# A change to a kernel

A Trainium2 kernel in raw Bass. Each change is traced through the code before it is run; then its result is given, and at the end why.

## The inputs

From the reference program:

~~~python
D_MODEL = 2048
BATCH = 1
SEQ = 256
DEPTH = 1
D_MIX = D_MODEL
D_RWKV = D_MIX // 2
RWKV_HEAD = 64
RWKV_HEADS = D_RWKV // RWKV_HEAD
D_POOL = D_MIX - D_RWKV
POOL_WINDOWS = (2, 4, 8, 16)
N_POOL_GROUPS = len(POOL_WINDOWS)
POOL_GROUP = D_POOL // N_POOL_GROUPS
DECAY_LORA = max(32, int(round(1.8 * D_RWKV ** 0.5 / 32)) * 32)
AAA_LORA = max(32, int(round(1.8 * D_RWKV ** 0.5 / 32)) * 32)
GATE_LORA = max(32, int(round(0.6 * D_RWKV ** 0.8 / 32)) * 32)
RWKV_SPLITS = (D_RWKV, 2 * D_RWKV, 3 * D_RWKV, 3 * D_RWKV + DECAY_LORA, 3 * D_RWKV + DECAY_LORA + AAA_LORA)
N_RWKV_COLS = 3 * D_RWKV + DECAY_LORA + AAA_LORA + GATE_LORA
D_IN = N_RWKV_COLS + D_POOL
D_FF = ((8 * D_MODEL // 3 + 255) // 256) * 256
CONV_WIDTH = 3
N_MOD = 6
RMS_EPS = 1e-6
GN_EPS = 64e-5
L2_EPS = 1e-12
D_CONV = D_MODEL // 2
N_HEADS = 16
N_KV_HEADS = 4
HEAD_DIM = 64
D_ATTN = N_HEADS * HEAD_DIM
D_KV = N_KV_HEADS * HEAD_DIM
WINDOW = 128
BLOCK = 128
ROPE_THETA = 10000.0
EPS = 1e-6
def setup_inputs(seed=0):
    out = dict(first_inputs(seed))
    for name, value in second_inputs(seed + 1).items():
        if name != "x":
            out[name + "_2"] = value
    return out
def setup_inputs(seed=0):
    import zlib
    import numpy as np
    out = dict(_drawn_inputs(seed))
    spreads = {}
    factors = {'a0': 3.887,
     'ln_x_w': 3.633,
     'ln_x_b': 8.0,
     'pool_b': 8.0,
     'conv_b': 7.147,
     'norm_mix_g_2': 2.962,
     'b_gate_2': 8.0,
     'sink_logits_2': 64.0,
     'norm_ffn_g_2': 14.03,
     'ffn_conv_b_2': 13.757,
     'norm_final_g_2': 7.875}
    for name, (base, spread) in spreads.items():
        noise = np.random.default_rng([zlib.crc32(name.encode()), seed]).standard_normal(out[name].shape)
        drawn = base * np.exp(spread * noise) if base else spread * noise
        out[name] = jnp.asarray(drawn.astype(out[name].dtype))
    for name, factor in factors.items():
        out[name] = (out[name] * factor).astype(out[name].dtype)
    return out
~~~

## The kernel

This version passes the check below. Parts that the changes do not touch are left out, as marked.

~~~python
from contextlib import ExitStack
import concourse.bass as bass
from concourse import mybir
ALU = mybir.AluOpType
ACT = mybir.ActivationFunctionType
AX = mybir.AxisListType
F32 = mybir.dt.float32
F32R = mybir.dt.float32r
P = 128
T = 256
DM = 2048
KT = DM // P
HEAD = 64
# ... lines 14 to 20 left out
CH = 64
CHUNK = 2048
HALF = CHUNK // 2
RING = 4
DKT = 15
NGROUP = 4
NQ = 16
NKV = 4
RMS_EPS = 1e-6
GN_EPS = 64e-5
L2_EPS = 1e-12
# ... lines 32 to 35 left out
SEGMENTS = 5
# ... lines 37 to 93 left out
N_CRES = 386
# ... lines 95 to 111 left out
    return HALF_STEPS.index(n) if n in HALF_STEPS else None
# ... lines 113 to 122 left out
FOUR_ORDER = {"wout": (0, 1, 2, 3, 8, 9, 10, 11, 12, 13, 14, 15, 4, 5, 6, 7), "up1": range(KT), "qkv": range(KT), "up2": range(KT)}
def blocks_program(nc, stream, x_in, param_in, lora_in, pool_w_in, pool_inv_in, res_in, wkv_in, att_in, out):
    with ExitStack() as ctx:
        def sb(name, shape, dt=F32):
            return ctx.enter_context(nc.sbuf_tensor(name, shape, dt))
        def sem(name):
            return ctx.enter_context(nc.semaphore(name))
# ... lines 130 to 134 left out
        x = sb("x", [P, KT, T])
        par = sb("par", [P, N_PARAM])
        res = sb("res", [P, N_CRES])
        mod = sb("mod", [P, 6, KT])
        gs = sb("gs", [P, 2, KT])
        om_mu = sb("om_mu", [P, 27])
        om_ka = sb("om_ka", [P, NR])
        pbs = sb("pbs", [P, NR])
# ... lines 143 to 149 stand in the diff
        joined = sb("joined", [P, 2, T])
        small = sb("small", [P, 32])
# ... lines 152 to 181 left out
        zmat = rec("zmat", [P, 8, CH])
# ... lines 183 to 193 left out
        t2 = rec("t2", [P, 2, T])
        dc = rec("dc", [P, 2, 4])
        cw = rec("cw", [P, N_CWKV])
        kk, bv, t1 = yb[:, 0:2], yb[:, 2:4], ft[:, :]
# ... lines 198 to 205 left out
        qkv = att("qkv", [P, 12, T])
# ... lines 207 to 213 left out
        prob = att("prob", [P, 2, 2, T])
        catt = att("catt", [P, N_CATT])
# ... lines 216 to 221 stand in the diff
        rms_eps = res[:, 384:385]
        gn_eps = res[:, 385:386]
        prodmask = cw[:, 0:256]
        eye = cw[:, 640:704]
        scanmask = cw[:, 704:960]
        cos, sin = catt[:, 0:256], catt[:, 256:512]
# ... lines 228 to 233 stand in the diff
        lora_loaded, wkv_loaded = sem("lora_loaded"), sem("wkv_loaded")
        pool_loaded, att_loaded = sem("pool_loaded"), sem("att_loaded")
        out_stored = sem("out_stored")
        hi_ready, lo_ready, half_used, tile_sum = sem("hi_ready"), sem("lo_ready"), sem("half_used"), sem("tile_sum")
        token_shifted, tapped, opened, gate_ready = sem("token_shifted"), sem("tapped"), sem("opened"), sem("gate_ready")
        ada_used, ada_copied, ada_turned, mod_ready = sem("ada_used"), sem("ada_copied"), sem("ada_turned"), sem("mod_ready")
        crep_ready, derived = sem("crep_ready"), sem("derived")
        sq_ready, ssq_ready, stat_ready, std_ready = sem("sq_ready"), sem("ssq_ready"), sem("stat_ready"), sem("std_ready")
        normed, ahi_ready, a_ready = sem("normed"), sem("ahi_ready"), sem("a_ready")
        xnew = sem("xnew")
        scaled, gated, silu_ready = sem("scaled"), sem("gated"), sem("silu_ready")
# ... lines 245 to 250 stand in the diff
        bonus_in, bonus_sum, bonus_added, prep_done = sem("bonus_in"), sem("bonus_sum"), sem("bonus_added"), sem("prep_done")
        products, products_masked, turned, tok_ready = sem("products"), sem("products_masked"), sem("turned"), sem("tok_ready")
        level_ready, level_z, level_zs, level_t, level_done = (
            sem("level_ready"), sem("level_z"), sem("level_zs"), sem("level_t"), sem("level_done"))
        wide_zero, widened, r_mm, r_ready, u_mm, u_ready = sem("wide_zero"), sem("widened"), sem("r_mm"), sem("r_ready"), sem("u_mm"), sem("u_ready")
        s_mm, s_ready, y_mm, y_ready = sem("s_mm"), sem("s_ready"), sem("y_mm"), sem("y_ready")
        mean_sum, centred, var_in, var_sum, gn_std, gn_out, mixed = (
            sem("mean_sum"), sem("centred"), sem("var_in"), sem("var_sum"), sem("gn_std"), sem("gn_out"), sem("mixed"))
        pool_z, pool_mm, pool_out = sem("pool_z"), sem("pool_mm"), sem("pool_out")
        rot_mm, roped, vt_mm, vt_ready = sem("rot_mm"), sem("roped"), sem("vt_mm"), sem("vt_ready")
        score_mm, masked, shifted, expd, divided = sem("score_mm"), sem("masked"), sem("shifted"), sem("expd"), sem("divided")
        av_mm, av_ready = sem("av_mm"), sem("av_ready")
        kk_half, kk_raw, normed_y, convolved = sem("kk_half"), sem("kk_raw"), sem("normed_y"), sem("convolved")
        yahi_ready, ya_ready, merged = sem("yahi_ready"), sem("ya_ready"), sem("merged")
        pt_mm, pt_ready, o_mm, oahi_ready, oa_ready = sem("pt_mm"), sem("pt_ready"), sem("o_mm"), sem("oahi_ready"), sem("oa_ready")
# ... lines 266 to 280 left out
        def pcol(name, n, count=1):
            return par[:, bass.ds(PCOL[name] + n, count)] if not isinstance(n, int) else par[:, PCOL[name] + n:PCOL[name] + n + count]
        def one(t, n):
            if isinstance(n, int):
                return t[:, n]
            return t[:, bass.ds(n, 1)].rearrange("p o n -> p (o n)")
        def col(t, n):
            return t[:, n:n + 1] if isinstance(n, int) else t[:, bass.ds(n, 1)]
        def flat(t):
            return t.rearrange("p a b -> p (a b)")
# ... lines 291 to 293 left out
        SUMS = ["x0", "x1", "x2", "x4", "x5"]
# ... lines 295 to 298 left out
            def link(ins):
                now["n"] += 1
                ins.then_inc(counter, 1)
                eng.wait_ge(counter, now["n"] + now["per"] * now["i"])
# ... lines 303 to 371 left out
        def _(pe):
# ... lines 373 to 376 left out
            def blocks_product(k, t, blocks, pair, starts, stops, ready=None):
                for n, (b, kt) in enumerate(blocks):
# ... lines 379 to 381 left out
                    last = n == len(blocks) - 1
# ... lines 383 to 409 left out
            def ada_chunk(r, n):
                kt = n % KT
# ... lines 412 to 414 left out
                src = raw[:, r % RING].rearrange("p k n -> p (k n)")
                for g in range(4):
                    mm = nc.tensor.matmul(ada[32 * g:32 * g + 32, :], crep[:, kt], src[:, 512 * g:512 * g + 512],
                                          start=kt == 0, stop=kt == KT - 1, tile_position=(0, 32 * g))
                mm.then_inc(ada_used, 1)
            def ada_turn(n):
                pe.wait_ge(ada_copied, n + 1)
                for b in range(4):
                    mm = nc.tensor.transpose(aux[:, b * P:(b + 1) * P], ada_row[:, b * P:(b + 1) * P], ident)
                mm.then_inc(ada_turned, 1)
# ... lines 425 to 440 stand in the diff
                for kt in range(KT):
                    ada_chunk(KT * v + kt, KT * v + kt)
                if v == 0:
                    ada_turn(0)
                else:
                    pe.wait_ge(mod_ready, 1)
# ... lines 447 to 452 stand in the diff
                if j >= 2:
                    pe.wait_ge(lora_out, 4 * (j - 2) + 4)
                for w, rows in enumerate((slice(0, LORA), slice(LORA, P))):
# ... lines 456 to 460 left out
            def lora_gate(j):
                pe.wait_ge(lora_out, 12 if j < 2 else 16)
                for p in range(2):
                    d = (2 * j + p) * P
                    dst = work[j % 4][:, p * T:(p + 1) * T]
# ... lines 466 to 469 left out
            def hold(signal, value):
                pe.wait_ge(signal, value)
                pe.sem_inc(pe_held, 1)
            def products_step(g):
                hold(prep_done, g + 1)
                for m in range(8):
                    q, p, hh = m // 4, m // 2 % 2, m % 2
                    rows = slice(64 * q, 64 * q + 64)
                    for e in range(2):
                        c = 2 * hh + e
                        for w in range(2):
                            dst = work[m // 2][64 * e:64 * e + 64, (m % 2) * 256 + w * 128:(m % 2) * 256 + w * 128 + 128]
                            mm = nc.tensor.matmul(dst, bk[rows, p, w, c * CH:(c + 1) * CH],
                                                  ar[rows, p, c].rearrange("p a t -> p (a t)"), start=True, stop=True,
                                                  tile_position=(64 * q, 64 * e))
                    if m % 2 == 1:
                        mm.then_inc(products, 1)
            def turn_step(g):
                pe.wait_ge(products_masked, 4 * g + 4)
                hold(token_shifted, LORA_CHUNKS + 6 + 6 * g)
                for n in range(12):
                    ph, w = n // 3, n % 3
                    p, hh = ph // 2, ph % 2
                    cols = slice(hh * P, hh * P + P)
                    src = vraw[:, p, cols] if w == 2 else bk[:, p, w, cols]
# ... lines 495 to 529 left out
            def av_step(g):
                hold(level_done, 6 * g + 1)
                for c in range(4):
                    e, heads = rows_of(c)
                    for m, p, q, ph in heads:
                        at = ((c // 2) * 4 + 2 * p + q) * CH
                        mm = nc.tensor.matmul(work[3][e:e + 64, at:at + CH], nb[e:e + 64, m, 2],
                                              tok[e:e + 64, ph, 2, 64 * q:64 * q + 64], start=True, stop=True,
                                              tile_position=(e, e))
                mm.then_inc(av_mm, 1)
            def r_step(g, c):
# ... lines 541 to 547 left out
            def u_step(g, c):
# ... lines 549 to 554 left out
                for m, p, q, ph in heads:
                    at = (2 * p + q) * CH
                    src = av[e:e + 64, 0, 2 * p + q] if c == 0 else rs[e:e + 64, 2 * p + q]
# ... lines 558 to 560 left out
            def s_step(g, c):
                hold(u_ready, 4 * g + c + 1)
                e, heads = rows_of(c)
                for keys, values, pair in ((1, None, 0), (0, us, 0), (1, None, 1), (0, us, 1)):
                    for m, p, q, ph in heads[2 * pair:2 * pair + 2]:
                        cols = slice(64 * q, 64 * q + 64)
# ... lines 567 to 570 left out
            def y_step(g, c):
# ... lines 572 to 577 left out
                for p in range(2):
# ... lines 579 to 581 left out
                    for values in (None, us):
                        for m, _, q, ph in heads[2 * p:2 * p + 2]:
                            rows = slice(64 * q, 64 * q + 64)
                            dst = work[3][rows, p * T + c * CH:p * T + (c + 1) * CH]
                            lhs = tok[e:e + 64, ph, 2, rows] if values is None else values[e:e + 64, 2 * p + q]
                            mm = nc.tensor.matmul(dst, lhs, nb[e:e + 64, m, 3 if values is None else 1],
                                                  start=values is None and c == 0, stop=values is not None,
                                                  tile_position=(e, 64 * q))
                mm.then_inc(y_mm, 1)
            def head_sum(src):
                return nc.tensor.matmul(aux[:, :], headones, flat(src[:, :]), start=True, stop=True)
            def mean_step(g):
                pe.wait_ge(y_ready, g + 1)
# ... lines 595 to 618 stand in the diff
                        12: (mean_step, ())}
                states = {(7, 1): 0, (9, 0): 1, (10, 1): 2}
                for part, steps in ((0, first), (1, then)):
# ... lines 622 to 624 left out
                    if part == 0 and n in between:
# ... lines 626 to 644 left out
            def opening():
                for n in range(16):
# ... lines 647 to 652 left out
                    if 5 <= n <= 8:
                        lora_gate(n - 5)
                    ada_chunk(ADA_PLACE[n], ADA0 + n)
                    if n == 6:
                        kk_step(0)
                    if n == 14:
                        bonus_step(0)
            def pool_step(j):
                pe.wait_ge(pool_z, j + 1)
                if j == 0:
# ... lines 663 to 670 left out
            def segment(s):
                last = s == SEGMENTS - 1
                for n in range(16):
                    steps = recurrence_step(n, s - 1)
                    for part in range(2):
                        for q in quarters(s, n, part):
                            quarter(s, q)
                        if part == 1 and n % 2 == 0 and not last:
                            for a in (n, n + 1):
                                ada_chunk(ADA_PLACE[KT * s + a], ADA0 + KT * s + a)
                        next(steps)
                    if n == 2:
                        pe.wait_ge(bonus_added, s)
                        ada_turn(s + 1)
                    if n == 7 and not last:
                        kk_step(s)
                    if n == 14 and not last:
                        bonus_step(s)
                    if 13 <= n and last:
# ... lines 690 to 711 left out
                with pe.Fori(0, 4) as i:
                    body(i)
# ... lines 714 to 725 stand in the diff
            loop("cvb", 12, 2, None)
            pe.wait_ge(att_loaded, 16)
            pe.wait_ge(tile_sum, FIRST_TILE["cvb"])
            for p in range(2):
                mm = nc.tensor.matmul(work[0][:, p * T:(p + 1) * T], rot, qkv[:, 8 + p], start=True, stop=True)
# ... lines 731 to 736 left out
            def attend(n, i, kv):
                j = 4 * kv + i
                if n == 0:
                    pe.wait_ge(roped, j + 2)
                    nc.tensor.matmul(work[0][:, 0:T], rot, one(qkv, 4 * kv + i), start=True, stop=True).then_inc(rot_mm, 1)
# ... lines 742 to 780 left out
            with pe.Fori(0, 4) as i:
                for n in range(8):
                    k = 2 * FIRST_CHUNK["ao"] + n
                    t = FIRST_TILE["ao"] + n
                    tile_wait(t, i, 8)
                    pair = ya2 if n % 2 == 0 else oa2
# ... lines 787 to 798 stand in the diff
            def cut_hi(k, i=0, dh=0, dr=0):
                if isinstance(i, int) and k + dh * i >= 2 * N_WEIGHT_CHUNKS:
# ... lines 801 to 808 left out
                cut_hi(2 * FIRST_CHUNK[phase] + n + 3, i, 2 * body, body if dr is None else dr)
            def done(phase, n, i, body):
# ... lines 811 to 817 stand in the diff
                    act.wait_ge(half_used, READ_BEFORE[fill])
                def four(i):
                    for q in range(4):
                        act.wait_ge(normed, 16 * (f if f == 0 else f - 1 if f < 4 else f - 2) + q + 1 + 4 * i)
                        if shift is None:
                            nc.scalar.activation(one(ahi, 4 * i + q), yb[:, q], ACT.Copy).then_inc(ahi_ready, 1)
                        else:
                            nc.scalar.activation(one(ahi, 4 * i + q), yb[:, q], ACT.Identity, bias=col(mod[:, shift], 4 * i + q))\
# ... lines 826 to 834 left out
            def square(name, ct, i, step, source):
# ... lines 836 to 838 left out
                nc.scalar.activation(ft[:, ct % 2], source, ACT.Square).then_inc(sq_ready, 1)
# ... lines 840 to 870 left out
            def lora_decay(j):
                act.wait_ge(lora_mm, j + 1)
                for w, (dst, bias) in enumerate(((mix, "w0"), (aa, "a0"))):
                    for p in range(2):
                        nc.scalar.activation(dst[:, 2 * j + p], work[2 * (j % 2) + w][:, p * T:(p + 1) * T], ACT.Sigmoid,
                                             bias=pcol(bias, 2 * j + p)).then_inc(lora_out, 1)
            def shifted_tile(s, m):
# ... lines 878 to 881 left out
                dst = (kraw, rraw, vraw)[m // 2][:, m % 2]
# ... lines 883 to 909 left out
            def variance_in(g):
                act.wait_ge(centred, g + 1)
# ... lines 912 to 918 stand in the diff
                    nc.scalar.activation(t2[:, p], t2[:, p], ACT.Identity, scale=pcol("ln_w", p + 2 * g), bias=pcol("ln_b", p + 2 * g))\
                        .then_inc(normed_y, 1)
            def decay_out(i):
                act.wait_ge(cumulated, i + 1)
                nc.scalar.activation(flat(ep[:]), flat(en[:]), ACT.Exp, scale=-EXP_HALF).then_inc(decays, 1)
                nc.scalar.activation(flat(ea[:]), flat(ea[:]), ACT.Exp, scale=-EXP_HALF).then_inc(decays, 1)
                act.wait_ge(decays, 2 + 3 * i)
                nc.scalar.activation(flat(en[:]), flat(en[:]), ACT.Exp, scale=EXP_HALF).then_inc(decays, 1)
            def square_keys(i):
                act.wait_ge(kk_raw, i + 1)
# ... lines 929 to 935 stand in the diff
                    return
# ... lines 937 to 939 left out
            def pool_outputs(j):
                act.wait_ge(pool_mm, j + 1)
                for d in range(2):
                    nc.scalar.activation(mix[:, NR + 2 * j + d], work[j % 3][:, d * T:(d + 1) * T], ACT.Identity,
                                         scale=pcol("pool_scale", 2 * j + d), bias=pbs[:, 2 * j + d:2 * j + d + 1])\
# ... lines 945 to 947 left out
            def segment(s):
                g, last = s - 1, s == SEGMENTS - 1
# ... lines 950 to 1021 left out
            def up(phase, conv, bias, tap, which):
                def tap_tile(j, i):
                    act.wait_ge(tile_sum, FIRST_TILE[phase] + j + 1 + 4 * i)
                    nc.scalar.activation(yb[:, j], joined[:, j % 2], ACT.Identity, scale=pcol(conv, 3 * j + tap + 12 * i),
                                         bias=pcol(bias, j + 4 * i)).then_inc(scaled, 1)
# ... lines 1027 to 1084 left out
            residual("wout", "x1", True)
            std("x1")
            fill_hi("h2", 3, "up1")
            up("up1", "conv_w", "conv_b", 2, 0)
# ... lines 1089 to 1095 stand in the diff
                lead("qkv", n, 0, 0)
            with act.Fori(0, 2) as i:
                for n in range(24):
                    lead("cvb", n, i, 12)
                    if n % 6 == 5:
                        act.wait_ge(opened, n // 6 + 1 + 4 * i)
                        nc.scalar.activation(one(yahi, n // 6 + 4 * i), ft[:, (n // 6) % 2], ACT.Copy).then_inc(yahi_ready, 1)
            act.wait_ge(vt_mm, 1)
            nc.scalar.activation(flat(vtok[:]), work[1][:, :], ACT.Copy).then_inc(vt_ready, 1)
            def attend(n, i, kv):
                j = 4 * kv + i
                if n == 2:
                    act.wait_ge(shifted, 2 * j + 1)
                    for e in range(2):
                        for b in range(2):
                            nc.scalar.activation(prob[:, e, b], prob[:, e, b], ACT.Exp, bias=small[:, 4 + 2 * e + b:5 + 2 * e + b],
                                                 accum_out=small[:, 12 + 2 * e + b:13 + 2 * e + b]).then_inc(expd, 1)
                    act.wait_ge(shifted, 2 * j + 2)
                    nc.scalar.activation(small[:, 8:12], small[:, 8:12], ACT.Exp).then_inc(expd, 1)
# ... lines 1115 to 1124 left out
            for kv in range(2):
                def body(i, kv=kv):
                    for n in range(8):
                        cut_hi(2 * FIRST_CHUNK["gates"] + 32 * kv + n + 3, i, 8, 4)
                        if n % 2 == 1:
                            j = 16 * kv + n // 2
                            act.wait_ge(tile_sum, FIRST_TILE["gates"] + j + 1 + 4 * i)
                            nc.scalar.activation(one(gates, j + 4 * i), one(gates, j + 4 * i), ACT.Sigmoid,
                                                 bias=pcol("b_gate", j + 4 * i)).then_inc(gate_ready, 1)
# ... lines 1134 to 1151 left out
            for q in range(1, 4, 2):
                act.wait_ge(xnew, KT + q + 1)
                act.dma_start(out[:, 4 * q:4 * q + 4], x[:, 4 * q:4 * q + 4]).then_inc(out_stored, 16)
        @block.vector
        def _(dve):
# ... lines 1157 to 1168 left out
            def join(dst, phase, j, i=0, per=0, four=False):
# ... lines 1170 to 1172 left out
                    dve.wait_ge(half_used, 2 * FIRST_CHUNK[phase] + (j + 1) * HALVES[phase] + HALVES[phase] * per * i)
                halves = tile_bank((phase, j) if four else FIRST_TILE[phase] + j).rearrange("p (h t) -> p t h", h=2)
# ... lines 1175 to 1188 stand in the diff
                    dve.wait_ge(ahi_ready, 16 * f + q + 1 + 4 * i)
                    nc.vector.scalar_tensor_tensor(out=one(alo, q + 4 * i), in0=yb[:, q],
                                                   scalar=0.0 if shift is None else col(mod[:, shift], q + 4 * i),
                                                   in1=one(ahi, q + 4 * i).bitcast(F32), op0=ALU.add, op1=ALU.subtract)\
                        .then_inc(a_ready, 1)
                def four(i):
                    normed_tile(0, i)
                    normed_tile(1, i)
                    for q in range(4):
                        if q < 2:
                            normed_tile(q + 2, i)
                        low_tile(q, i)
                four(0)
                if phase is None:
                    with dve.Fori(1, 4) as i:
                        four(i)
                else:
                    lead(phase, 0, 0, 0)
                    for i in range(1, 4):
                        four(i)
                        for n in {1: (1,), 2: (2, 3), 3: (4, 5, 6, 7)}[i]:
                            lead(phase, n, 0, 0)
# ... lines 1211 to 1215 left out
            def mod_columns(n):
                dve.wait_ge(ada_turned, n + 1)
                src = aux[:, :].rearrange("p (b g r) -> p g b r", b=4, g=4)[:, :, :, 0]
                dst = mod[:, n].rearrange("p (g b) -> p g b", g=4)
                bias = pcol("b_ada", KT * n, KT).rearrange("p (g b) -> p g b", g=4)
# ... lines 1221 to 1241 left out
            def preparation(n, i):
                late = 1 if i else 0
                if n == 1:
# ... lines 1245 to 1247 left out
                    for p in range(2):
                        ins = nc.vector.tensor_tensor_scan(en[:, p], scanmask, one(mix, p + 2 * i), 0.0, ALU.mult, ALU.add)
                        link(ins)
                    nc.vector.tensor_tensor(ea[:], en[:], kept(mix, 2 * i), ALU.subtract).then_inc(cumulated, 1)
                if n == 4 + 2 * late:
                    dve.wait_ge(token_shifted, LORA_CHUNKS + 2 + 6 * i)
                    nc.vector.tensor_scalar(kk[:, 0], kraw[:, 0], pcol("k_k", 2 * i), None, ALU.mult).then_inc(kk_half, 1)
                    dve.wait_ge(kk_half, i + 1)
# ... lines 1256 to 1264 stand in the diff
                    for p in range(2):
                        link(nc.vector.tensor_scalar(t1[:, p], one(aa, p + 2 * i), pcol("k_a", p + 2 * i), col(om_ka, p + 2 * i),
# ... lines 1267 to 1272 stand in the diff
                    link(nc.vector.tensor_tensor(bk[:, :, 0], bk[:, :, 0], en[:], ALU.mult))
                if n == 10 + late:
                    link(nc.vector.scalar_tensor_tensor(out=t1[:, 0], in0=rraw[:, 0], scalar=pcol("r_k", 2 * i), in1=t1[:, 0],
                                                        op0=ALU.mult, op1=ALU.mult))
                    nc.vector.scalar_tensor_tensor(out=t1[:, 1], in0=rraw[:, 1], scalar=pcol("r_k", 2 * i + 1), in1=t1[:, 1],
# ... lines 1278 to 1286 left out
            def bonus_value(i):
                dve.wait_ge(bonus_sum, i + 1)
                dve.wait_ge(token_shifted, LORA_CHUNKS + 6 + 6 * i)
                nc.vector.tensor_tensor(bv, aux[:, :].rearrange("p (a t) -> p a t", a=2), vraw[:], ALU.mult).then_inc(bonus_added, 1)
# ... lines 1291 to 1344 left out
            def y_out(g):
                dve.wait_ge(y_mm, 4 * g + 4)
                nc.vector.tensor_copy(flat(t2[:]), work[3][:, :]).then_inc(y_ready, 1)
            def centre(g):
                dve.wait_ge(mean_sum, g + 1)
                nc.vector.scalar_tensor_tensor(out=flat(t2[:]), in0=aux[:, :], scalar=-1.0 / HEAD, in1=flat(t2[:]), op0=ALU.mult,
# ... lines 1351 to 1358 stand in the diff
                nc.vector.tensor_tensor(kept(mix, 2 * g), t2[:], kept(g_sb, 2 * g), ALU.mult).then_inc(mixed, 1)
            def recurrence(n, g):
# ... lines 1361 to 1388 left out
                    centre(g)
# ... lines 1390 to 1395 stand in the diff
                pooled = m - 6 if s == 0 else m + 2
# ... lines 1397 to 1407 left out
            def segment(s):
                last = s == SEGMENTS - 1
# ... lines 1410 to 1452 left out
            def residual_tile(phase, j, i, scale):
                t = FIRST_TILE[phase] + j
                dst = one(x, j + 4 * i)
# ... lines 1456 to 1554 left out
            def down(phase, scale):
                def body(i):
                    for j in range(4):
# ... lines 1558 to 1560 left out
                        residual_tile(phase, j, i, scale)
                with dve.Fori(0, 3) as i:
                    enter(i, 0, 4)
                    body(i)
# ... lines 1565 to 1571 stand in the diff
            fill_lo("h2", lambda n: col(gs[:, 1], n), 3, phase="up1")
            up("up1", "conv_w", ((1, 1), (0, 2)), 0)
            nc.vector.memset(eps_sum, RMS_EPS).then_inc(derived, 1)
            nc.vector.memset(eps_twice, RMS_EPS * RMS_EPS).then_inc(derived, 1)
            link(nc.vector.tensor_tensor(gs[:, 0], pcol("norm_f_g", 0, KT), pcol("norm_mix_g", 0, KT), ALU.mult))
            dve.wait_ge(derived, 5)
# ... lines 1578 to 1586 stand in the diff
                    for j in (2 * n - 16, 2 * n - 15):
                        join(qkv[:, j], "qkv", j, four=True)
                if n % 2 == 1:
                    join(qkv[:, n // 2], "qkv", n // 2)
                scaled_x("norm_f_g", n - 8)
            with dve.Fori(0, 2) as i:
                enter(i, 0, 12)
                for n in range(24):
# ... lines 1595 to 1600 left out
                    if n % 6 == 3:
# ... lines 1602 to 1606 left out
                        nc.vector.scalar_tensor_tensor(out=yb[:, 2, 0:T - 1], in0=yb[:, 1, 1:T], scalar=pcol("conv_a_w", cvj + 2),
                                                       in1=yb[:, 2, 0:T - 1], op0=ALU.mult, op1=ALU.add).then_inc(convolved, 1)
# ... lines 1609 to 1677 left out
            with dve.Fori(0, 4) as i:
                enter(i, 0, 8)
                for n in range(8):
# ... lines 1681 to 1683 left out
                    part = (n // 2) % 2
# ... lines 1685 to 1688 left out
                    if n % 2 == 1:
                        nc.vector.tensor_tensor(ft[:, part], yb[:, 2 * part], yb[:, 2 * part + 1], ALU.add).then_inc(merged, 1)
                        dve.wait_ge(ahi_ready, 16 * FILLS.index("gmix") + n // 2 + 1 + 4 * i)
                        nc.vector.tensor_tensor(one(alo, ct), ft[:, part], one(ahi, ct).bitcast(F32), ALU.subtract).then_inc(a_ready, 1)
                leave(0, 4)
            residual("mix", None)
            reciprocal_std("x4")
            fill_lo("u2", lambda n: pcol("norm_ffn_g", n), None, phase="up2")
            up("up2", "conv2_w", ((0, 1), (2, -1)), 1)
            down("down2", None)
            reciprocal_std("x5")
# ... lines 1700 to 1706 stand in the diff
            def sum_squares(name):
                s = SUMS.index(name)
                if s:
                    pool.wait_ge(stat_ready, s)
                if name == "x2":
                    link(nc.gpsimd.memset(wssq[:], 0.0))
                nc.gpsimd.memset(ssq[:], 0.0).then_inc(ssq_ready, 1)
                def add(q, i):
                    pool.wait_ge(sq_ready, 16 * s + q + 1 + 2 * i)
# ... lines 1716 to 1718 left out
                    nc.gpsimd.tensor_tensor(ssq[:], ssq[:], ft[:, q], ALU.add).then_inc(ssq_ready, 1)
# ... lines 1720 to 1741 left out
            for j in range(NPOOL):
# ... lines 1743 to 1746 left out
                src, dst = pad_a, pad_b
                for level in range(j + 1):
                    step = 1 << level
                    link(nc.gpsimd.tensor_tensor(dst[:, :, 16:16 + T], src[:, :, 16:16 + T], src[:, :, 16 - step:16 + T - step], ALU.add))
                    src, dst = dst, src
# ... lines 1752 to 1771 left out
        part = t[:, :, DKT * c:DKT * c + DKT]
# ... lines 1773 to 1783 left out
    res = np.concatenate([np.eye(128), np.ones((128, 128)), p // 64 == j // 64, np.full((128, 1), RMS_EPS),
                          np.full((128, 1), GN_EPS)], 1).astype(f)
# ... lines 1786 to 1814 left out
    ada = a["w_ada"][0].reshape(KT, 128, 6, DM).transpose(2, 0, 1, 3).reshape(6 * KT, 128, DM)
    order = [h for j in range(NR) for h in ((j, j + 4) if j < 4 else (j + 4, j + 8))]
    cols = np.concatenate([np.arange(64 * h, 64 * h + 64) for h in order])
# ... lines 1818 to 1869 left out
    res, wkv, att, inv = _constants()
# ... lines 1871 to 1881 left out
~~~

## The check

Each version is built for the chip and then run in the instruction-level simulator with its race detector on. The run must end, and the outputs must be finite and agree with the reference within bounds. A version can fail by a data race, a semaphore race, a deadlock, NaN or inf, wrong values, a read of memory that it has not written, or a refusal by the build. The simulator fills memory that was never written with NaN and refuses most reads of bytes that still belong to an earlier tile. The race detector takes semaphore waits and drains, with what follows from them, as order. Queue order serves between TensorE's matmuls and transposes, except in the row-tile case below; on another engine it does not order a compute instruction's write after an earlier compute instruction's read, whatever the distance. It also counts as data races, when nothing orders them, two engines on one PSUM bank and 32-partition quadrant, reads included; two matmuls from different row tiles of one tiling mode into one bank and quadrant; and two Pool instructions in which different Q7 cores both read or both write the same 16 partitions, the cores being counted from each operand's start partition. A wait on an engine's compute instruction covers its earlier compute instructions. Most reads of SBUF or PSUM bytes last written under another tensor's name are refused, padding included.

## Change 1, to the kernel above

~~~diff
--- before.py
+++ after.py
@@ -143,7 +143,6 @@
         crep = sb("crep", [P, KT, 32])
         ada_row = sb("ada_row", [P, 512])
         ssq = sb("ssq", [P, T])
-        rstd = sb("rstd", [P, T])
         wssq = sb("wssq", [P, T])
         yb = sb("yb", [P, 4, T])
         ft = sb("ft", [P, 2, T])
@@ -216,6 +215,8 @@
         pt = yb
         eps_sum = joined[:, 0, 0:P]
         eps_twice = small[:, 24:25]
+        row_norm, twice_norm, key_cols, group_cols = small[:, 26:28], small[:, 28:30], small[:, 0:8], small[:, 8:16]
+        head_pair = res[:, 256:384].rearrange("p (h d) -> p h d", h=2)[:, :, 0]
         ident = res[:, 0:128]
         ones = res[:, 128:256]
         headones = res[:, 256:384]
@@ -228,6 +229,7 @@
         rot, band = catt[:, 512:640], catt[:, 640:1152]
         bank = [ctx.enter_context(nc.psum_tensor(f"bank{n}", [P, 512], F32)) for n in range(8)]
         aux, ada = bank[2], bank[3]
+        rstd, rstd_twice = aux[:, T:2 * T], ada[:, T:2 * T]
         work = bank[4:8]
         raw_full = [sem(f"raw_full{n}") for n in range(RING)]
         x_loaded, par_loaded, res_loaded = sem("x_loaded"), sem("par_loaded"), sem("res_loaded")
@@ -245,6 +247,9 @@
         ffhi_ready, ff_ready = sem("ffhi_ready"), sem("ff_ready")
         dve_chain, pool_chain = sem("dve_chain"), sem("pool_chain")
         twice_ready, twice_std, constants, weighed = sem("twice_ready"), sem("twice_std"), sem("constants"), sem("weighed")
+        kk_cols, kk_wide, kk_scaled = sem("kk_cols"), sem("kk_wide"), sem("kk_scaled")
+        gn_cols, gn_wide = sem("gn_cols"), sem("gn_wide")
+        rows_ready, rows_wide, twice_rows, twice_wide = sem("rows_ready"), sem("rows_wide"), sem("twice_rows"), sem("twice_wide")
         pe_held, pool_held = sem("pe_held"), sem("pool_held")
         lora_act, lora_mm, lora_out = sem("lora_act"), sem("lora_mm"), sem("lora_out")
         cumulated, decays, kk_sq, kk_sum, kk_norm = sem("cumulated"), sem("decays"), sem("kk_sq"), sem("kk_sum"), sem("kk_norm")
@@ -425,16 +430,28 @@
             def stat(name):
                 n = SUMS.index(name)
                 pe.wait_ge(ssq_ready, 16 * (n + 1))
+                def token_sums(dst, terms):
+                    for b in range(2):
+                        for t, (src, column) in enumerate(terms):
+                            mm = nc.tensor.matmul(dst[:, b:b + 1], src[:, b * P:(b + 1) * P], column, start=t == 0,
+                                                  stop=t == len(terms) - 1)
+                    return mm
+                one_col, eps_col = ones[:, 0:1], eps_sum[:, 0:1]
+                pe.wait_ge(sq_ready, 16 * (n + 1))
                 if name == "x2":
                     pe.wait_ge(constants, 1)
-                    nc.tensor.matmul(ada[:, 0:T], ones, wssq[:], start=True, stop=False)
-                    nc.tensor.matmul(ada[:, 0:T], eps_sum, ssq[:], start=False, stop=False)
-                    pe.wait_ge(sq_ready, 16 * (n + 1))
-                    nc.tensor.matmul(ada[:, 0:T], ones, yb[:, 1], start=False, stop=False)
-                    nc.tensor.matmul(ada[:, 0:T], eps_sum, ft[:, 1], start=False, stop=True).then_inc(twice_ready, 1)
-                nc.tensor.matmul(aux[:, 0:T], ones, ssq[:], start=True, stop=False)
-                pe.wait_ge(sq_ready, 16 * (n + 1))
-                nc.tensor.matmul(aux[:, 0:T], ones, ft[:, 1], start=False, stop=True).then_inc(stat_ready, 1)
+                    token_sums(ada, ((wssq, one_col), (ssq, eps_col), (yb[:, 1], one_col), (ft[:, 1], eps_col))).then_inc(twice_ready, 1)
+                token_sums(aux, ((ssq, one_col), (ft[:, 1], one_col))).then_inc(stat_ready, 1)
+            def spread(dst, cols, signal):
+                for b in range(2):
+                    mm = nc.tensor.matmul(dst[:, b * P:(b + 1) * P], cols[:, b:b + 1].to_broadcast([P, P]), ident, start=True, stop=True)
+                mm.then_inc(signal, 1)
+            def spread_norm(name):
+                if name == "x2":
+                    pe.wait_ge(twice_rows, 1)
+                    spread(rstd_twice, twice_norm, twice_wide)
+                pe.wait_ge(rows_ready, SUMS.index(name) + 1)
+                spread(rstd, row_norm, rows_wide)
             pe.wait_ge(res_loaded, 16)
             pe.wait_ge(crep_ready, 1)
             for v in range(2):
@@ -447,6 +464,7 @@
                     ada_turn(1)
             pe.wait_ge(mod_ready, 2)
             stat("x0")
+            spread_norm("x0")
             for n in range(2 * LORA_CHUNKS):
                 full_half("lora", n, 0, 0, "h1")
             def lora_decay(j):
@@ -595,24 +613,41 @@
                 if g == NGROUP - 1:
                     pe.wait_ge(mod_ready, 6)
                 else:
-                    pe.wait_ge(kk_norm, g + 2)
+                    pe.wait_ge(kk_scaled, g + 2)
                 head_sum(t2).then_inc(mean_sum, 1)
+            def head_columns(src):
+                for j in range(4):
+                    mm = nc.tensor.matmul(aux[:, 2 * j:2 * j + 2], src[:, j * P:(j + 1) * P], head_pair, start=True, stop=True)
+                return mm
+            def spread_heads(cols):
+                for j in range(4):
+                    for h in range(2):
+                        mm = nc.tensor.matmul(aux[HEAD * h:HEAD * h + HEAD, j * P:(j + 1) * P],
+                                              cols[:, 2 * j + h:2 * j + h + 1].to_broadcast([P, HEAD]), ident,
+                                              start=True, stop=True, tile_position=(0, HEAD * h))
+                return mm
             def var_step(g):
                 pe.wait_ge(var_in, g + 1)
-                head_sum(zmat).then_inc(var_sum, 1)
+                head_columns(flat(zmat[:])).then_inc(var_sum, 1)
+            def var_spread(g):
+                pe.wait_ge(gn_cols, g + 1)
+                spread_heads(group_cols).then_inc(gn_wide, 1)
+            def kk_spread(i):
+                pe.wait_ge(kk_cols, i + 1)
+                spread_heads(key_cols).then_inc(kk_wide, 1)
             def kk_step(i):
                 pe.wait_ge(kk_sq, i + 1)
                 pe.wait_ge(mod_ready, i + 2)
-                head_sum(t2).then_inc(kk_sum, 1)
+                head_columns(flat(t2[:])).then_inc(kk_sum, 1)
             def bonus_step(i):
                 pe.wait_ge(bonus_in, i + 1)
                 if i:
-                    pe.wait_ge(gn_std, i)
+                    pe.wait_ge(gn_out, i)
                 head_sum(t1).then_inc(bonus_sum, 1)
             def recurrence_step(n, g):
                 first = {0: (products_step, ()), 1: (z_step, (0,)), 2: (t_step, (1,)), 3: (t_step, (2,)),
                          4: (t_step, (3,)), 5: (t_step, (4,)), 6: (t_step, (5,)), 7: (u_step, (0,)),
-                         8: (r_step, (1,)), 10: (u_step, (2,)), 11: (r_step, (3,)), 13: (var_step, ())}
+                         8: (r_step, (1,)), 10: (u_step, (2,)), 11: (r_step, (3,)), 13: (var_step, ()), 14: (var_spread, ())}
                 between = {3: av_step}
                 then = {0: (turn_step, ()), 1: (z_step, (1,)), 2: (z_step, (2,)), 3: (z_step, (3,)), 4: (z_step, (4,)),
                         5: (z_step, (5,)), 8: (u_step, (1,)), 9: (r_step, (2,)), 11: (u_step, (3,)),
@@ -714,12 +749,14 @@
             first_four("wout", "mixed")
             loop("wout", 4, 4, None, 1)
             stat("x1")
+            spread_norm("x1")
             first_four("up1", "h2")
             for n in range(8):
                 full_half("up1", n, 1, 4, free=n < 4)
             loop("up1", 4, 22, None, 2)
             down("down1", 0)
             stat("x2")
+            spread_norm("x2")
             first_four("qkv", "u1")
             for n in range(8, 24):
                 full_half("qkv", n, 0, 0, free=n < 12)
@@ -787,12 +824,14 @@
                     product(k, i, 8, t, [(b, b) for b in range(8)], pair, True, True)
             loop("mix", 4, 4, "gmix")
             stat("x4")
+            spread_norm("x4")
             first_four("up2", "u2")
             for n in range(8):
                 full_half("up2", n, 1, 4, free=n < 4)
             loop("up2", 4, 22, None, 2)
             down("down2", 1)
             stat("x5")
+            spread_norm("x5")
         SCALED = {"lora": 0, "wkv": 3, "up1": 3 + 6 * NGROUP, "up2": 3 + 6 * NGROUP + 2 * NF}
         @block.scalar
         def _(act):
@@ -811,7 +850,7 @@
                 act.wait_ge(half_used, 2 * FIRST_CHUNK[phase] + n + 1 + 2 * body * i)
             def std(name):
                 act.wait_ge(stat_ready, SUMS.index(name) + 1)
-                nc.scalar.activation(rstd[:], aux[:, 0:T], ACT.Sqrt, bias=rms_eps, scale=1.0 / DM).then_inc(std_ready, 1)
+                nc.scalar.activation(row_norm, aux[:, 0:2], ACT.Sqrt, bias=rms_eps, scale=1.0 / DM).then_inc(std_ready, 1)
             def fill_hi(fill, shift, phase=None):
                 f = FILLS.index(fill)
                 if READ_BEFORE[fill]:
@@ -912,7 +951,7 @@
                 nc.scalar.activation(flat(zmat[:]), flat(t2[:]), ACT.Square).then_inc(var_in, 1)
             def group_std(g):
                 act.wait_ge(var_sum, g + 1)
-                nc.scalar.activation(flat(zmat[:]), aux[:, :], ACT.Sqrt, bias=gn_eps, scale=1.0 / HEAD).then_inc(gn_std, 1)
+                nc.scalar.activation(group_cols, aux[:, 0:8], ACT.Sqrt, bias=gn_eps, scale=1.0 / HEAD).then_inc(gn_std, 1)
             def group_affine(g):
                 act.wait_ge(gn_out, 1 + g)
                 for p in range(2):
@@ -929,7 +968,7 @@
                 nc.scalar.activation(flat(t2[:]), flat(kk), ACT.Square).then_inc(kk_sq, 1)
             def key_norm(i):
                 act.wait_ge(kk_sum, i + 1)
-                nc.scalar.activation(flat(t2[:]), aux[:, :], ACT.Sqrt).then_inc(kk_norm, 1)
+                nc.scalar.activation(key_cols, aux[:, 0:8], ACT.Sqrt).then_inc(kk_norm, 1)
             def high_parts(s, n):
                 h = half_started(s, n)
                 if h is None or (h % 2 and s and s < SEGMENTS - 1):
@@ -1089,7 +1128,7 @@
             down("down1", "x2")
             act.dma_start(catt[:], att_in).then_inc(att_loaded, 16)
             act.wait_ge(twice_ready, 1)
-            nc.scalar.activation(wssq[:], ada[:, 0:T], ACT.Sqrt, bias=eps_twice, scale=1.0 / DM).then_inc(twice_std, 1)
+            nc.scalar.activation(twice_norm, ada[:, 0:2], ACT.Sqrt, bias=eps_twice, scale=1.0 / DM).then_inc(twice_std, 1)
             std("x2")
             fill_hi("u1", None, "qkv")
             for n in range(8, 24):
@@ -1175,14 +1214,15 @@
                 nc.vector.tensor_reduce(dst, halves, AX.X, ALU.add).then_inc(tile_sum, 1)
             def reciprocal_std(name):
                 dve.wait_ge(std_ready, SUMS.index(name) + 1)
-                link(nc.vector.reciprocal(rstd[:], rstd[:]))
+                nc.vector.reciprocal(row_norm, row_norm).then_inc(rows_ready, 1)
+                dve.wait_ge(rows_wide, SUMS.index(name) + 1)
             def fill_lo(fill, scale, shift, rstd=rstd, phase=None):
                 f = FILLS.index(fill)
                 u = f if f == 0 else f - 1 if f < 4 else f - 2
                 def normed_tile(q, i):
                     if not (isinstance(i, int) and i == 0):
                         dve.wait_ge(a_ready, 16 * f + q + 1 + 4 * i - 4)
-                    nc.vector.scalar_tensor_tensor(out=yb[:, q], in0=one(x, q + 4 * i), scalar=scale(q + 4 * i), in1=rstd[:],
+                    nc.vector.scalar_tensor_tensor(out=yb[:, q], in0=one(x, q + 4 * i), scalar=scale(q + 4 * i), in1=rstd,
                                                    op0=ALU.mult, op1=ALU.mult).then_inc(normed, 1)
                 def low_tile(q, i):
                     dve.wait_ge(normed, 16 * u + q + 1 + 4 * i)
@@ -1256,9 +1296,8 @@
                     nc.vector.tensor_scalar(kk[:, 1], kraw[:, 1], pcol("k_k", 2 * i + 1), None, ALU.mult).then_inc(kk_raw, 1)
                 if n == 7 + 2 * late:
                     dve.wait_ge(kk_norm, i + 1)
-                    link(nc.vector.tensor_scalar(t2[:], t2[:], L2_EPS, None, ALU.max))
-                    link(nc.vector.reciprocal(t2[:], t2[:]))
-                    link(nc.vector.tensor_tensor(kk, kk, t2[:], ALU.mult))
+                    link(nc.vector.tensor_scalar(key_cols, key_cols, L2_EPS, None, ALU.max))
+                    nc.vector.reciprocal(key_cols, key_cols).then_inc(kk_cols, 1)
                 if n == 8:
                     if i == 0:
                         dve.wait_ge(lora_out, 16)
@@ -1267,6 +1306,9 @@
                                                      ALU.mult, ALU.add))
                     link(nc.vector.tensor_tensor(t1, t1, kraw[:], ALU.mult))
                 if n == 9 + late:
+                    dve.wait_ge(kk_wide, i + 1)
+                    nc.vector.tensor_tensor(kk, kk, aux[:, :].rearrange("p (a t) -> p a t", a=2), ALU.mult).then_inc(kk_scaled, 1)
+                    dve.wait_ge(kk_scaled, i + 1)
                     dve.wait_ge(decays, 3 * i + 3)
                     link(nc.vector.tensor_tensor(bk[:, :, 1], t1, en[:], ALU.mult))
                     link(nc.vector.tensor_tensor(bk[:, :, 0], kk, kept(aa, 2 * i), ALU.mult))
@@ -1351,8 +1393,10 @@
                                                op1=ALU.add).then_inc(centred, 1)
             def normalise(g):
                 dve.wait_ge(gn_std, g + 1)
-                link(nc.vector.reciprocal(zmat[:], zmat[:]))
-                nc.vector.tensor_tensor(flat(t2[:]), flat(t2[:]), flat(zmat[:]), ALU.mult).then_inc(gn_out, 1)
+                nc.vector.reciprocal(group_cols, group_cols).then_inc(gn_cols, 1)
+            def scale_group(g):
+                dve.wait_ge(gn_wide, g + 1)
+                nc.vector.tensor_tensor(flat(t2[:]), flat(t2[:]), aux[:, :], ALU.mult).then_inc(gn_out, 1)
             def finish_group(g):
                 dve.wait_ge(normed_y, 2 * g + 2)
                 link(nc.vector.tensor_tensor(t2[:], t2[:], bv, ALU.add))
@@ -1390,6 +1434,8 @@
                 if n == 13:
                     normalise(g)
                 if n == 14:
+                    scale_group(g)
+                if n == (14 if g == NGROUP - 1 else 15):
                     finish_group(g)
             def joined_tile(s, m):
                 t = FIRST_TILE["wkv"] + wkv_tile(s, m)
@@ -1565,7 +1611,7 @@
                     leave(0, 3)
                 body(3)
             def scaled_x(name, kt):
-                nc.vector.scalar_tensor_tensor(out=x[:, kt], in0=x[:, kt], scalar=pcol(name, kt), in1=rstd[:],
+                nc.vector.scalar_tensor_tensor(out=x[:, kt], in0=x[:, kt], scalar=pcol(name, kt), in1=rstd,
                                                op0=ALU.mult, op1=ALU.mult).then_inc(xnew, 1)
             residual("wout", 2, True)
             reciprocal_std("x1")
@@ -1578,9 +1624,12 @@
             dve.sem_inc(constants, 1)
             down("down1", 5)
             dve.wait_ge(twice_std, 1)
-            link(nc.vector.reciprocal(wssq[:], wssq[:]))
-            fill_lo("u1", lambda n: col(gs[:, 0], n), None, wssq, "qkv")
-            reciprocal_std("x2")
+            nc.vector.reciprocal(twice_norm, twice_norm).then_inc(twice_rows, 1)
+            dve.wait_ge(std_ready, SUMS.index("x2") + 1)
+            nc.vector.reciprocal(row_norm, row_norm).then_inc(rows_ready, 1)
+            dve.wait_ge(twice_wide, 1)
+            fill_lo("u1", lambda n: col(gs[:, 0], n), None, rstd_twice, "qkv")
+            dve.wait_ge(rows_wide, SUMS.index("x2") + 1)
             for n in range(8, 24):
                 lead("qkv", n, 0, 0)
                 if n < 10:
@@ -1700,7 +1749,7 @@
             dve.wait_ge(weighed, KT)
             for q in range(4):
                 nc.vector.tensor_tensor(x[:, 4 * q:4 * q + 4], x[:, 4 * q:4 * q + 4],
-                                        rstd[:].unsqueeze(1).to_broadcast([P, 4, T]), ALU.mult).then_inc(xnew, 1)
+                                        rstd.unsqueeze(1).to_broadcast([P, 4, T]), ALU.mult).then_inc(xnew, 1)
         @block.gpsimd
         def _(pool):
             link, enter, leave = make_chain(pool, pool_chain)
~~~

### Trace

1. Hunks in order.
- Buffers: `rstd` SBUF tensor removed. New views `row_norm` = small 26:28, `twice_norm` = small 28:30, `key_cols` = small 0:8, `group_cols` = small 8:16, and `head_pair` over res.
- PSUM: `rstd` = bank 2 columns 256:512, `rstd_twice` = bank 3 columns 256:512.
- Nine semaphores added: `kk_cols`, `kk_wide`, `kk_scaled`, `gn_cols`, `gn_wide`, `rows_ready`, `rows_wide`, `twice_rows`, `twice_wide`.
- PE `stat`: one-column sums into aux/ada columns 0:2; `spread` and `spread_norm` added, called after x0.
- PE head sums: `mean_step` waits on `kk_scaled`; `head_columns`, `spread_heads`, `var_spread` and `kk_spread` added; `kk_step` and `var_step` write aux columns 0:8; `bonus_step` waits on `gn_out`; dictionary entry 14 is `var_spread`.
- PE tail: `spread_norm` after x1, x2, x4, x5.
- ACT: `std`, `group_std`, `key_norm` and the twice root write small columns.
- DVE: `reciprocal_std`, `fill_lo`, the key norm at n 7 and n 9, `normalise`/`scale_group`, `finish_group` timing, `scaled_x`, the x2 path, the final multiply.

2. Views. `small` is [P, 32]; the largest new end is 30, and `eps_twice` at 24:25 stays clear. `head_pair` takes columns 256 and 320 of res; the constants give `p // 64 == j // 64` there, so column 0 selects partitions 0–63 and column 1 selects 64–127. Both are in `res`, covered by `res_loaded`. Shapes close.

3. `stat("x0")`. For b=0, `start=t == 0` with ssq, then ft[:, 1] accumulates into aux column 0; b=1 does the same for column 1. Does the second start damage column 0? The Trainium skill's PSUM page says a first matmul clears written bits over the bank and quadrants, not data. Column 0's group has already ended, so its sum stays. In x2 each column likewise runs its four terms before the next column starts. Closed.

4. Token order. Column b of row_norm holds tokens 128b to 128b+127 on partitions. `spread` has lhsT [128, 128] with every column equal to cols[:, b], and rhs ident, so out[m, n] = cols[n, b]. Output columns b*128 onward are those tokens, broadcast over partitions. Values are right.

5. Ordering for x0. PE increments `stat_ready`; ACT waits on it, reads aux 0:2, writes `row_norm`, increments `std_ready`. DVE waits, inverts in place, increments `rows_ready` to 1. PE waits `SUMS.index + 1` = 1, writes aux 256:512, increments `rows_wide`. DVE waits for 1 before any `normed_tile`. The ACT read of bank 2 precedes the PE write through that chain. Before it, `pe.wait_ge(mod_ready, 2)` covers the DVE read of the turned ada row. No same-bank overlap here.

6. DVE operands. `scalar_tensor_tensor` with x in SBUF and in1 = aux has one PSUM tensor input, which is legal. `reciprocal` is in SBUF. Closed.

7. Does PE write bank 2 while DVE still reads `rstd` in the h1 fill? In `opening`, `ada_chunk` writes bank 3, and the first printed bank 2 write is `kk_step(0)` at n=6. It waits `kk_sq` ≥ 1, which ACT raises after `kk_raw`, itself raised by a DVE instruction after the whole fill. A wait on a DVE instruction covers earlier ones. Closed as far as printed; the banks of the lora halves are in left-out lines.

8. Key norm, i=0. PE `kk_step(0)`: four matmuls into aux columns 0:8, `kk_sum` = 1. ACT `key_norm(0)` waits 1, writes `key_cols`, `kk_norm` = 1. DVE at n=7 waits 1, clamps, inverts, and increments `kk_cols` to 1. At n=9 DVE runs `dve.wait_ge(kk_wide, i + 1)`, needing `kk_wide` ≥ 1.

9. Who raises `kk_wide`? The only increment is `spread_heads(key_cols).then_inc(kk_wide, 1)` inside `def kk_spread(i)`. Is that function called? Each possible site:
- `opening` calls `kk_step(0)` at n=6 and `bonus_step(0)` at n=14; no added line stands there.
- `segment` calls `kk_step(s)` at n=7 and `bonus_step(s)` at n=14; unchanged.
- The edited `first` dictionary gains only `14: (var_spread, ())`.
- `bonus_step` itself goes to `head_sum(t1)` without it.

10. Could a left-out line call it? Left-out lines are not touched by the change. The function and its semaphore are both introduced by the diff, and every added line of the diff is printed. An old line naming `kk_spread` would have named something undefined in the passing code. The added lines contain the definition and no call, so `kk_wide` stays 0.

11. Consequence. DVE stops at preparation n=9, i=0. The later step n=10 supplies the bonus products in t1, so PE at opening n=14 waits `bonus_in` ≥ 1 and also stops. ACT and the rest then starve behind both. `kk_scaled`, needed by `mean_step`, never rises either. No timing lets this pass.

12. By contrast, the group norm pair is complete: `var_step` at 13, `gn_std`, `normalise` raising `gn_cols`, `var_spread` at 14 raising `gn_wide`, `scale_group` raising `gn_out`. That sharpens the finding: the key side lacks its counterpart call.

13. Other places. `spread_heads` writes 64-partition outputs at columns 0 and 64 with `tile_position=(0, HEAD * h)`, column tiles of one row tile, so no row-tile conflict arises. The later reads of `rstd` in bank 2 and `rstd_twice` in bank 3 beside `first_four` products depend on `tile_bank`, left out; they come after the opening, so cannot be met first. The stride-zero stationary operand steps only along the free dimension; dim 0 still steps one row, and the Trainium skill states no rule against a repeated element there.

14. Ranking. The missing spread is certain on every schedule and sits in the opening; possible bank conflicts in later phases are unreached. The forecast is a hang, with DVE waiting on `kk_wide` and PE on `bonus_in`.

Verdict before the run: it deadlocks (chance of passing: 3 in 100).

### Result

The version deadlocked.

~~~text
DeadlockException: Deadlock detected!
simulate(): machine quiescent with 44 timeline(s) still parked — deadlock:
  core 0 I-11596: parked on SemWait { wait: SyncWait { sync_type: semaphore, id: 146, ant_name: Some("kk_wide"), wait_mode: sem_ge_imm, wait_value: Some(1), wait_reg: None }, receive_overhead_ns: 7 }
  core 0 I-1209: parked on SemWait { wait: SyncWait { sync_type: semaphore, id: 113, ant_name: Some("lo_ready"), wait_mode: sem_ge_imm, wait_value: Some(19), wait_reg: None }, receive_overhead_ns: 29 }
~~~

## Trying a fix

Step 9 found this: the first parked timeline awaits `kk_wide` >= 1, and no code calls `kk_spread`. The other printed wait, `lo_ready` >= 19, is likely PE behind DVE. The call is due after each `kk_step`: `opening` once, `segment` unless last.

~~~diff
--- before.py
+++ after.py
@@ -691,4 +691,6 @@
                     if n == 6:
                         kk_step(0)
+                    if n == 8:
+                        kk_spread(0)
                     if n == 14:
                         bonus_step(0)
@@ -720,4 +722,6 @@
                     if n == 7 and not last:
                         kk_step(s)
+                    if n == 9 and not last:
+                        kk_spread(s)
                     if n == 14 and not last:
                         bonus_step(s)
~~~

`kk_cols` comes from preparation 7 in the opening and 9 later; the spreads follow at PE steps 8 and 9, before `kk_wide` is needed and before `mean_step` or `bonus_step` reuses the bank. The order of the left-out DVE steps could still form a cycle. Larger risks were hidden until now: `rstd` and `rstd_twice` share banks 2 and 3 with possible `first_four` products, and the delayed `finish_group` might meet a new `bv`. Chance of passing: 57 in 100.

The patched version passed the check.

The pass confirms that the two added calls supply the missing increments in time for every group, and that the feared cycle, bank conflict and overwritten `bv` do not arise under the checker; the patched version was not run on a chip. The patch cures the fault and keeps the whole change. TensorE now waits for `kk_cols` at two new places, which the data needs. No run tested either call alone, and placing them relied in part on left-out lines.

## Why change 1 failed

The deciding rule comes from the code: a wait for at least a count needs increments that are really issued and add up to that count, and a helper that is only defined issues none.

Before the change one `head_sum(t2)` summed and spread at once, so `kk_norm` announced a full-width result and the key norm needed no second TensorE step.

A chip would hang as well; the Trainium skill's page on debugging hangs names unsatisfiable semaphore waits as a cause.

The trace in hindsight. The trace's forecast of a deadlock was right, and by the real cause. Steps 9 and 10 decided it: one increment, inside an uncalled function, with the left-out lines excluded because the name is new in the diff.

Step 11, "so PE at opening n=14 waits `bonus_in` ≥ 1 and also stops", is likely false, as is step 14's "PE on `bonus_in`". The message shows I-1209 parked on `lo_ready` ≥ 19, likely TensorE at an earlier wait, though it names no engine and prints only two of 44 timelines.

The patched version settles under the checker the doubt in step 13 about `tile_bank` and `first_four`, and step 7's about the lora banks. Both rested on left-out lines.

To carry over. When a change adds a helper that holds the only increment of a new semaphore, look for its call on the issuing engine for every group that waits, not just for its definition.
